# A change to a kernel

A Trainium2 kernel in raw Bass. Each change is traced through the code before it is run; then its result is given, and at the end why.

## The inputs

From the reference program:

~~~python
D_MODEL = 1024
BATCH = 1
SEQ = 512
DEPTH = 1
MIX_WIDTH = D_MODEL
RET_HEADS = 4
RET_DK = MIX_WIDTH // 2 // RET_HEADS
RET_DV = MIX_WIDTH // 2 // RET_HEADS
RET_CHUNK = 128
ATT_HEADS = 4
ATT_DH = MIX_WIDTH // 2 // ATT_HEADS
DILATED_CONFIGS = ((128, 1), (512, 4), (2048, 16))
ATT_BLOCK = 128
ROPE_THETA = 10000.0
N_EXPERTS = 32
TOP_K = 4
D_EXPERT = D_MODEL
SWIGLU_LIMIT = 7.0
SWIGLU_ALPHA = 1.702
MOE_BLOCK = 128
NORM_EPS = 1e-5
IN_SIZES = (RET_HEADS * RET_DK, RET_HEADS * RET_DK, RET_HEADS * RET_DV, RET_HEADS * RET_DV,
            ATT_HEADS * ATT_DH, ATT_HEADS * ATT_DH, ATT_HEADS * ATT_DH)
D_IN = sum(IN_SIZES)
D_CAT = RET_HEADS * RET_DV + ATT_HEADS * ATT_DH
kernel_name = "hybrid_retention_dilated_moe_block"
_drawn_inputs = setup_inputs
def setup_inputs(seed: int = 0) -> dict:
    key = jax.random.key(seed)
    ks = jax.random.split(key, 12)
    f32 = jnp.float32
    nrm = lambda k, shape, scale: jax.random.normal(k, shape, f32) * scale
    return {
        "x": nrm(ks[0], (BATCH, SEQ, D_MODEL), 1.0),
        "norm_mix_g": 1.0 + nrm(ks[1], (DEPTH, D_MODEL), 0.02),
        "w_in": nrm(ks[2], (DEPTH, D_MODEL, D_IN), D_MODEL ** -0.5),
        "w_out": nrm(ks[3], (DEPTH, D_CAT, D_MODEL), D_CAT ** -0.5),
        "norm_ffn_g": 1.0 + nrm(ks[4], (DEPTH, D_MODEL), 0.02),
        "w_router": nrm(ks[5], (DEPTH, D_MODEL, N_EXPERTS), D_MODEL ** -0.5),
        "b_router": nrm(ks[6], (DEPTH, N_EXPERTS), 0.01),
        "w_gate_up": nrm(ks[7], (DEPTH, N_EXPERTS, D_MODEL, 2 * D_EXPERT), D_MODEL ** -0.5),
        "b_gate_up": nrm(ks[8], (DEPTH, N_EXPERTS, 2 * D_EXPERT), 0.01),
        "w_down": nrm(ks[9], (DEPTH, N_EXPERTS, D_EXPERT, D_MODEL), D_EXPERT ** -0.5),
        "b_down": nrm(ks[10], (DEPTH, N_EXPERTS, D_MODEL), 0.01),
        "norm_final_g": 1.0 + nrm(ks[11], (D_MODEL,), 0.02),
    }
def setup_inputs(seed=0):
    import zlib
    import numpy as np
    out = dict(_drawn_inputs(seed))
    spreads = {}
    factors = {'b_gate_up': 8.0, 'b_down': 8.0, 'norm_final_g': 2.828}
    for name, (base, spread) in spreads.items():
        noise = np.random.default_rng([zlib.crc32(name.encode()), seed]).standard_normal(out[name].shape)
        drawn = base * np.exp(spread * noise) if base else spread * noise
        out[name] = __import__('jax').numpy.asarray(drawn.astype(out[name].dtype))
    for name, factor in factors.items():
        out[name] = (out[name] * factor).astype(out[name].dtype)
    return out
~~~

## The kernel

This version passes the check below. Parts that the changes do not touch are left out, as marked.

~~~python
import concourse.bass as bass
from concourse import mybir
import math
import numpy as np
F32 = mybir.dt.float32
F32R = mybir.dt.float32r
U32 = mybir.dt.uint32
I32 = mybir.dt.int32
ALU = mybir.AluOpType
ACT = mybir.ActivationFunctionType
AX = mybir.AxisListType
P = 128
S = 512
D = 1024
NC = S // P
KD = D // P
H = 4
DH = 128
GW = H * DH
E = 32
TOPK = 4
EPS = 1e-5
LIMIT = 7.0
# ... lines 24 to 27 left out
KU = 4
UW = 512
UNIT = KU * UW
RAW = 4
# ... lines 32 to 35 left out
MW = 1024
# ... lines 37 to 40 left out
U_OUT = 2 * NG
U_MOE = U_OUT + 4
U_GU = 8
U_DN = 4
U_E = U_GU + U_DN
U_LOOP = U_MOE + U_GU
# ... lines 47 to 50 left out
C_TRI = C_ID + P
C_ONE = C_TRI + P
C_IOTA = C_ONE + P
C_TOK = C_IOTA + E
C_OFF = C_TOK + NC
C_SEL = C_OFF + 4
# ... lines 57 to 59 left out
C_SMALL = C_NUM + 1
# ... lines 61 to 73 left out
def constants():
# ... lines 75 to 86 left out
    pair = np.arange(3 * E)
# ... lines 88 to 110 left out
def build(nc, x, norm_mix_g, w_in, w_out, norm_ffn_g, w_router, b_router,
# ... lines 112 to 119 left out
    def place(offset, name, cols, dt=F32):
        t = nc.alloc_sbuf_tensor_at(name, [P, *cols], dt, offset=offset)
        return t, (offset + int(np.prod(cols)) * 4 + 31) // 32 * 32
# ... lines 123 to 127 left out
    cst, o = place(o, "cst", [C_SMALL])
# ... lines 129 to 137 left out
    area = (o + 63) // 64 * 64
    K = 1024
    hT_hi, _ = place(area, "hT_hi", [KD, S], F32R)
    hT_lo, _ = place(area + 16 * K, "hT_lo", [KD, S], F32R)
    qT, _ = place(area + 32 * K, "qT", [H, S])
    kT, _ = place(area + 40 * K, "kT", [H, S])
    avt, _ = place(area + 48 * K, "avt", [NC, GW])
    rvt, _ = place(area + 56 * K, "rvt", [NC, GW])
    rgt, _ = place(area + 64 * K, "rgt", [NC, GW])
    cat_att, _ = place(area + 72 * K, "cat_att", [NC, GW])
    rot, _ = place(area + 80 * K, "rot", [2, GW])
    rtmp, _ = place(area + 84 * K, "rtmp", [GW])
    prob, _ = place(area + 86 * K, "prob", [3, S])
    probT, _ = place(area + 92 * K, "probT", [S])
    mix, o = place(area + 94 * K, "mix", [M_SMALL])
    assert o <= nc.sbuf_usable_end, (o, nc.sbuf_usable_end)
    raw_a, _ = place(area + 80 * K, "raw_a", [UNIT])
    raw_b, _ = place(area + 94 * K, "raw_b", [UNIT])
    squares0, _ = place(area + 32 * K, "squares0", [NC, D])
    catT_hi, _ = place(area, "catT_hi", [KD, S], F32R)
    catT_lo, _ = place(area + 16 * K, "catT_lo", [KD, S], F32R)
    cat_ret, _ = place(area + 48 * K, "cat_ret", [NC, GW])
    st0, _ = place(area + 86 * K, "st0", [1280])
    st1, _ = place(area + 80 * K, "st1", [1280])
    decay23, _ = place(area + 94 * K, "decay23", [2, S])
    decay01, _ = place(area + 98 * K, "decay01", [2, S])
    rT, _ = place(area + 48 * K, "rT", [KD, S])
    hn, _ = place(area + 32 * K, "hn", [NC, D])
    g_row, _ = place(area + 64 * K, "g_row", [D])
# ... lines 167 to 171 left out
    masks, o = place(o, "masks", [NC, E], F32R)
    tri_r, o = place(o, "tri_r", [P], F32R)
    ones_r, o = place(o, "ones_r", [P], F32R)
    pair_gate, o = place(o, "pair_gate", [NC, E])
    pair_pos, o = place(o, "pair_pos", [NC, E])
    prod, _ = place(area + 70 * K, "prod", [NC * TOPK, E])
# ... lines 178 to 182 left out
    squares, _ = place(area + 88 * K, "squares", [D])
    slots, o = place(area, "slots", [S])
    has, o = place(o, "has", [NC, P], F32R)
    pairs, o = place(o, "pairs", [NC, E + 2, 8])
    pair, o = place(o, "pair", [NC, 8], F32R)
    tab, o = place(o, "tab", [E + 1, 4])
    tab_over, o = place(o, "tab_over", [4])
# ... lines 190 to 196 stand in the diff
    ov_eq, o = place(o, "ov_eq", [3 * E])
    ovt, o = place(o, "ovt", [3 * E])
    ov_out, o = place(o, "ov_out", [2])
    ov_int, o = place(o, "ov_int", [2], I32)
    assert o <= area + 24 * K
    wlo3, _ = place(area + 64 * K, "wlo3", [UNIT], F32R)
    xT_hi, _ = place(area + 24 * K, "xT_hi", [KD, P], F32R)
    xT_lo, _ = place(area + 28 * K, "xT_lo", [KD, P], F32R)
    bdn_raw, _ = place(area + 48 * K, "bdn_raw", [D])
# ... lines 206 to 213 stand in the diff
    assert o <= nc.sbuf_usable_end, (o, nc.sbuf_usable_end)
    xg, _ = place(area + 48 * K, "xg", [D])
    act, _ = place(area + 52 * K, "act", [D])
    actT_hi, _ = place(area + 56 * K, "actT_hi", [KD, P], F32R)
    actT_lo, _ = place(area + 60 * K, "actT_lo", [KD, P], F32R)
    y, _ = place(area + 72 * K, "y", [D])
# ... lines 220 to 227 stand in the diff
    y_lo, _ = place(area + 36 * K, "y_lo", [D], F32R)
    ps = nc.alloc_psum_tensor("ps", [P, 8, UW], F32)
    ident = cst[:, C_ID:C_ID + P]
    ones = cst[:, C_ONE:C_ONE + P]
    def sem(name):
        return nc.alloc_semaphore(name)
    raw_full = [sem(f"raw_full{r}") for r in range(RAW)]
    moe_full = [sem(f"moe_full{r}") for r in range(RAW_E)]
    hi_done, lo_done = sem("hi_done"), sem("lo_done")
    used = sem("units_used")
    x_in = [sem(f"x_in{c}") for c in range(NC)]
    cst_in, mix_in, gmix_in = sem("cst_in"), sem("mix_in"), sem("gmix_in")
    slots_in, pairs_init, ones_s = sem("slots_in"), sem("pairs_cleared"), sem("ones_ready")
# ... lines 241 to 247 stand in the diff
    dve = sem("vector_chain")
# ... lines 249 to 258 left out
    x1_s = sem("residual_added")
# ... lines 260 to 262 left out
    logit_s, mask_s, pos_s = sem("logits_ready"), sem("masks_ready"), sem("positions_ready")
# ... lines 264 to 277 stand in the diff
    act_tr, aT_hi, aT_lo = sem("act_transposed"), sem("actT_hi"), sem("actT_lo")
    y_s = sem("y_ready")
# ... lines 280 to 282 left out
                                          sem("last_rows_summed"))
# ... lines 284 to 292 stand in the diff
    wout_v = w_out[0].rearrange("(k p) (g c) -> p g k c", p=P, c=UW)
# ... lines 294 to 318 left out
    with block as block:
        @block.sync
        def _(sp):
            def load(n, i, source):
                if last_in_slot(n) is not None:
                    sp.wait_ge(lo_done, i * U_E + (last_in_slot(n) + 1))
                elif n >= U_MOE:
                    sp.wait_ge(r_pv, H)
                    sp.wait_ge(rot_tr, 16)
                sp.dma_start(raw_unit(slot_of(n), KU if n < U_MOE else KM), source).then_inc(full(n)[0], 16)
            def gate_up_source(e, u):
# ... lines 330 to 335 stand in the diff
            for n in range(1, U_LOOP):
                if n == U_MOE + RAW_E:
                    for c in range(NC):
                        sp.wait_ge(x1_s, NC + c + 1)
                        sp.dma_start(acc_rows[c * P:(c + 1) * P, :], x1[:, c, :]).then_inc(x1_out, 16)
                    for c in range(NC):
                        sp.wait_ge(hn_s, c + 1)
                        sp.dma_start(h_rows[c * P:(c + 1) * P, :], hn[:, c, :]).then_inc(hn_out, 16)
                if n < U_MOE:
# ... lines 345 to 357 stand in the diff
            for c in range(NC):
                sp.dma_start(x1[:, c, :], acc_rows[c * P:(c + 1) * P, :]).then_inc(x_back[c], 16)
            sp.wait_ge(ov_s, 32)
            sp.wait_ge(lo_done, U_ALL)
            total = sp.value_load(ov_total[0:1, 0:1], min_val=0, max_val=NOVER)
            with sp.If(total > 0):
# ... lines 364 to 369 stand in the diff
                                src = gate_up_source(bass.ds(e, 1), u)
                            else:
                                src = down_source(bass.ds(e, 1), u - U_GU)
                            sp.dma_start(raw_unit(u % RAW, KM), src.rearrange("p e k c -> p (e k) c")).then_inc(v_full[u % RAW], 16)
            for c in range(NC):
                sp.wait_ge(f_out, c + 1)
                sp.dma_start(out[0, c * P:(c + 1) * P, :], x1[:, c, :]).then_inc(stored, 16)
            sp.wait_ge(stored, 16 * NC)
        @block.gpsimd
        def _(pl):
            chain = [0]
            def link(ins):
# ... lines 382 to 387 stand in the diff
            pl.dma_start(decay23[:, :, :], decay_d[:, 2 * S:4 * S].rearrange("p (h m) -> p h m", h=2)).then_inc(dec23_in, 16)
            pl.wait_ge(c_tr, H)
            with nc.allow_non_contiguous_dma(reason="rows of 128 bytes, and 1024 gains onto partitions"):
                pl.dma_start(wr[:, :, :], w_router[0].rearrange("(k p) e -> p k e", p=P)).then_inc(router_in, 16)
                pl.dma_start(gffn[:, :], norm_ffn_g[0].rearrange("(k p) -> p k", p=P)).then_inc(router_in, 16)
                pl.dma_start(br[:, :], b_router[0:1, :].to_broadcast([P, E])).then_inc(router_in, 16)
            pl.wait_ge(r_cat, H)
            pl.dma_start(g_row[:, :], norm_ffn_g[0:1, :].to_broadcast([P, D])).then_inc(ffn_g_in, 16)
            pl.wait_ge(ffn_g_in, 16)
            pl.wait_ge(cst_in, 16)
            nc.gpsimd.tensor_copy(tri_r[:, :], cst[:, C_TRI:C_TRI + P]).then_inc(ones_s, 1)
            nc.gpsimd.tensor_copy(ones_r[:, :], ones).then_inc(ones_s, 1)
            for c in range(NC):
                pl.wait_ge(x1_s, NC + c + 1)
                nc.gpsimd.tensor_tensor(hn[:, c, :], x1[:, c, :], g_row[:, :], ALU.mult).then_inc(hn_gain, 1)
            pl.wait_ge(logit_s, 2)
            pl.dma_start(slots[:, :], slots_d).then_inc(slots_in, 16)
# ... lines 405 to 413 stand in the diff
                nc.gpsimd.tensor_copy(pair[:, :, 0:4], pairs[:, :, bass.ds(e, 1), 0:4].rearrange("p c e f -> p c (e f)"))
                pl.drain()
                for c in range(NC):
                    last = nc.gpsimd.tensor_scalar(has[:, c, :], numbers, pair[:, c, 3:4].bitcast(F32),
                                                   None, ALU.is_equal)
                last.then_inc(done, 1)
            def store_table(rows, done):
                nc.gpsimd.tensor_tensor(rows, slot_sums[:, :], cst[:, C_OFF:C_OFF + 4], ALU.add)
                pl.drain()
                nc.gpsimd.tensor_tensor(rows[:, 1:2], rows[:, 1:2], rows[:, 2:3], ALU.add).then_inc(done, 1)
            def expert_rows(e):
                return tab[:, bass.ds(e, 1), :].rearrange("p e f -> p (e f)")
            def gather(rows, done):
                nc.gpsimd.tensor_copy(idx_gather[:, 0:1], rows[:, 0:1])
                pl.drain()
                pl.indirect_dma_start(out=xg[:, :], out_offset=None, in_=h_rows,
                                      in_offset=bass.IndirectOffsetOnAxis(ap=idx_gather[:, 0:1], axis=0),
# ... lines 431 to 435 left out
            def scatter_rows(source, done):
# ... lines 437 to 449 stand in the diff
            pl.wait_ge(last_pair, 1)
            find_slots(2, slots[:, 0:P], has_s)
# ... lines 452 to 462 stand in the diff
            scatter_rows(x1[:, 0, :], scattered)
# ... lines 464 to 466 left out
            with pl.Fori(0, E - 2) as i:
# ... lines 468 to 475 stand in the diff
                gather(expert_rows(i + 3), gathered)
                pl.wait_ge(y_s, i + 2)
                pl.wait_ge(scattered, i * 16 + 16)
                scatter(expert_rows(i), scattered)
            pl.wait_ge(y_s, E)
            pl.wait_ge(scattered, 16 * (E - 1))
            scatter(expert_rows(E - 2), scattered)
            pl.wait_ge(used, U_ALL - U_DN)
# ... lines 484 to 488 left out
            with pl.If(total > 0):
                pl.wait_ge(used, U_ALL)
                pl.wait_ge(has_tr, 1)
                pl.wait_ge(yhi_s, 1)
                with pl.Fori(0, NOVER) as i:
# ... lines 494 to 500 stand in the diff
                        store_table(tab_over[:, :], v_tab)
                        gather(tab_over[:, :], v_gather)
                        pl.wait_ge(v_add, i * NC + NC)
        @block.scalar
        def _(act_e):
            def hi(n, i=0):
                act_e.wait_ge(*full(n, i))
                if n >= SPLIT:
                    act_e.wait_ge(used, i * U_E + units_before_split(n))
                nc.scalar.activation(whi_slot(n), raw_slot(slot_of(n)), ACT.Copy).then_inc(hi_done, 1)
# ... lines 511 to 536 left out
            for b in range(8 * NG):
# ... lines 538 to 557 left out
                if 20 <= b < 20 + NC * H:
# ... lines 559 to 561 left out
                    nc.scalar.activation(prob[:, j % 3, 0:kw], prob[:, j % 3, 0:kw], ACT.Exp, scale=SCALE,
                                         bias=small[:, 5, j:j + 1]).then_inc(a_exp, 1)
# ... lines 564 to 580 left out
            for h in range(H):
                act_e.wait_ge(c_tr, h + 1)
                nc.scalar.activation(catT_hi[:, H + h, :], ps[:, 6 + h % 2, :], ACT.Copy).then_inc(c_hi, 1)
# ... lines 584 to 586 left out
            for h in range(H):
                act_e.wait_ge(c_tr, H + h + 1)
# ... lines 589 to 594 stand in the diff
                nc.scalar.activation(rT[:, 4 * g:4 * g + 4, c * P:(c + 1) * P],
                                     ps[:, 4 + t % 2, :].rearrange("p (j t) -> p j t", j=4), ACT.Copy).then_inc(rT_s, 1)
# ... lines 597 to 599 left out
            for c in range(NC):
                act_e.wait_ge(x1_s, NC + c + 1)
# ... lines 602 to 605 left out
                store_residual(NC + c)
# ... lines 607 to 614 stand in the diff
                    act_e.wait_ge(top_s, 1)
                    nc.scalar.activation(gates[:, :, :], gates[:, :, :], ACT.Exp).then_inc(gexp_s, 1)
                act_e.wait_ge(hn_gain, c + 1)
                nc.scalar.activation(hn[:, c, :], hn[:, c, :], ACT.Copy, scale=small[:, 3, c:c + 1]).then_inc(hn_s, 1)
            def sigmoid(e, i=0):
                act_e.wait_ge(used, i * U_E + (U_MOE + U_GU // 2 if e == 0 else U_LOOP + (e - 1) * U_E + U_GU // 2))
# ... lines 621 to 624 left out
            def tokens_hi(e, i=0):
                act_e.wait_ge(x_tr, i + (e + 1))
                nc.scalar.activation(xT_hi[:, :, :].rearrange("p k t -> p (k t)"),
                                     ps[:, 6:8, :].rearrange("p b t -> p (b t)"), ACT.Copy).then_inc(x_hi, 1)
            def features_hi(e, i=0, into=actT_hi):
                act_e.wait_ge(act_tr, i + (e + 1))
                nc.scalar.activation(into[:, :, :].rearrange("p k t -> p (k t)"),
                                     ps[:, 6:8, :].rearrange("p b t -> p (b t)"), ACT.Copy).then_inc(aT_hi, 1)
            def gated_rows(column, rows_out, units):
                act_e.wait_ge(used, units)
                act_e.wait_ge(scattered, rows_out)
                act_e.wait_ge(tab_s, column + 1)
                nc.scalar.activation(y[:, :], ps[:, 4:6, :].rearrange("p b t -> p (b t)"), ACT.Copy,
                                     scale=tab[:, bass.ds(column, 1), 1]).then_inc(y_s, 1)
            def copy_table(e, i=0):
# ... lines 640 to 657 stand in the diff
            hi(26)
            hi(27)
# ... lines 660 to 667 stand in the diff
                    act_e.dma_start(ov_lists[0:1, k, :], ov_int[0:16, k:k + 1]).then_inc(ov_s, 16)
            with act_e.Fori(0, E - 2) as i:
# ... lines 670 to 675 left out
                sigmoid(1, i)
# ... lines 677 to 684 stand in the diff
            hi(30, i)
# ... lines 686 to 736 left out
        def _(v):
            chain = [0]
            def link(ins):
                chain[0] += 1
                ins.then_inc(dve, 1)
                v.wait_ge(dve, chain[0])
# ... lines 743 to 791 left out
            def decayed(h):
# ... lines 793 to 802 left out
                for kc in range(NC):
                    bank, off = st_bank[kc]
# ... lines 805 to 917 left out
            with nc.allow_low_precision(reason="sums of at most a one are exact"):
                nc.vector.tensor_reduce(out=masks[:, :, :], in_=onehot[:, :, :].rearrange("p (c k) e -> p c e k", c=NC),
                                        op=ALU.add, axis=AX.X).then_inc(mask_s, 1)
# ... lines 921 to 925 left out
            link(nc.vector.tensor_tensor(prod[:, :, :], onehot[:, :, :],
                                         gates[:, :, :].rearrange("p c k -> p (c k)").unsqueeze(2).to_broadcast([P, NC * TOPK, E]),
                                         ALU.mult))
            link(nc.vector.tensor_reduce(out=pair_gate[:, :, :], in_=prod[:, :, :].rearrange("p (c k) e -> p c e k", c=NC),
                                         op=ALU.add, axis=AX.X))
            v.wait_ge(pairs_init, 1)
# ... lines 932 to 942 stand in the diff
                    v.wait_ge(pair_tr, e)
                link(nc.vector.tensor_copy(pair[:, :, 0:4], pairs[:, :, e, 0:4]))
                for c in range(NC):
# ... lines 946 to 953 stand in the diff
            def gate_glu(e, i=0):
                v.wait_ge(sig_s, i + (e + 1))
                nc.vector.tensor_tensor(sig[:, :], ps[:, 0:2, :].rearrange("p b t -> p (b t)"), sig[:, :], ALU.mult).then_inc(glu_s, 1)
            def clamp_lin(e, i=0):
                v.wait_ge(used, i * U_E + (U_MOE + U_GU if e == 0 else U_LOOP + (e - 1) * U_E + U_GU))
                nc.vector.tensor_scalar(lin[:, :], ps[:, 2:4, :].rearrange("p b t -> p (b t)"), LIMIT + 1.0, 1.0 - LIMIT,
                                        ALU.min, ALU.max).then_inc(lin_s, 1)
            def activated(e, i=0):
                v.wait_ge(glu_s, i + (e + 1))
                v.wait_ge(lin_s, i + (e + 1))
                nc.vector.scalar_tensor_tensor(out=act[:, :], in0=sig[:, :], scalar=GATED_MAX, in1=lin[:, :], op0=ALU.min,
                                               op1=ALU.mult).then_inc(act_s, 1)
            def tokens_lo(e, i=0):
                v.wait_ge(x_hi, i + (e + 1))
                nc.vector.tensor_tensor(xT_lo[:, :, :].rearrange("p k t -> p (k t)"),
                                        ps[:, 6:8, :].rearrange("p b t -> p (b t)"),
                                        xT_hi[:, :, :].rearrange("p k t -> p (k t)").bitcast(F32),
                                        ALU.subtract).then_inc(x_lo, 1)
            def features_lo(e, i=0, hi_part=actT_hi, into=actT_lo):
                v.wait_ge(aT_hi, i + (e + 1))
                nc.vector.tensor_tensor(into[:, :, :].rearrange("p k t -> p (k t)"),
# ... lines 975 to 983 stand in the diff
                lo(n)
# ... lines 985 to 990 left out
            v.wait_ge(counts_s, 1)
# ... lines 992 to 1052 left out
            v.wait_ge(total_s, 1)
            total = v.value_load(ov_total[0:1, 0:1], min_val=0, max_val=NOVER)
            v.sem_inc(v_act, 1)
            with v.If(total > 0):
                with v.Fori(0, NOVER) as i:
                    with v.If(i < total):
                        v.wait_ge(v_tr, i * 2 + 1)
                        nc.vector.tensor_copy(xT32[:, :, :].rearrange("p k t -> p (k t)"),
                                              ps[:, 6:8, :].rearrange("p b t -> p (b t)")).then_inc(v_xT, 1)
                        v.wait_ge(v_sig, i + 1)
# ... lines 1063 to 1071 stand in the diff
                        nc.vector.tensor_copy(actT32[:, :, :].rearrange("p k t -> p (k t)"),
                                              ps[:, 6:8, :].rearrange("p b t -> p (b t)")).then_inc(v_aT, 1)
                        for c in range(NC):
                            v.wait_ge(v_out, i * NC + (c + 1))
                            v.wait_ge(x_back[c], 16)
                            nc.vector.tensor_tensor(x1[:, c, :], x1[:, c, :],
                                                    ps[:, 2 * (c % 2):2 * (c % 2) + 2, :].rearrange("p b t -> p (b t)"),
                                                    ALU.add).then_inc(v_add, 1)
# ... lines 1080 to 1101 left out
        def _(pe):
            mm = nc.tensor.matmul
# ... lines 1104 to 1107 left out
            def unit_chunk(n, out_ap, x_hi_of, x_lo_of, first, opened, closed):
                if first:
                    hi_ready(n)
                for k in range(KU):
                    w_hi_ap, _ = unit_part(n, k)
# ... lines 1113 to 1116 left out
                for k in range(KU):
                    _, w_lo_ap = unit_part(n, k)
# ... lines 1119 to 1188 left out
            def ret_scores(h):
# ... lines 1190 to 1194 left out
                for kc in range(NC):
                    bank, off = st_bank[kc]
# ... lines 1197 to 1232 left out
            def transpose_cat(q):
                src, bank = (cat_att, 6 + q % 2) if q < H else (cat_ret, 4 + q % 2)
# ... lines 1235 to 1249 left out
            def out_project(n, c):
# ... lines 1251 to 1257 left out
                k0 = KU * (1 - part)
# ... lines 1259 to 1299 left out
            route(2 * NC - 1)
# ... lines 1301 to 1316 stand in the diff
                if e > 1:
                    pe.wait_ge(aT_hi, i + (e - 1))
                    pe.wait_ge(aT_lo, i + (e - 1))
                for j in range(KD):
                    last = nc.tensor.transpose(ps[:, 6 + j // 4, (j % 4) * P:(j % 4 + 1) * P], xg[:, j * P:(j + 1) * P], ident)
                last.then_inc(x_tr, 1)
            def features(e, i=0, last_one=False):
# ... lines 1324 to 1329 left out
                    pe.wait_ge(x_lo, i + (e + 2))
# ... lines 1331 to 1373 stand in the diff
                pe.wait_ge(aT_lo, i + (e + 1))
                pe.wait_ge(y_s, i + (e + 1))
# ... lines 1376 to 1378 left out
            pe.wait_ge(tab_raw, 1)
            table(1)
            tokens(0)
            pe.wait_ge(counts_s, 1)
            gate_up(U_MOE, 0)
            pe.wait_ge(x_lo, 1)
            tokens(1)
# ... lines 1386 to 1391 stand in the diff
            features(E - 1, last_one=True)
            down_units(U_ALL - 2 * U_DN, E - 2, (2, 3))
            pe.wait_ge(gate4_s, 1)
            pe.wait_ge(glu_s, E)
# ... lines 1396 to 1408 left out
            with pe.If(total > 0):
# ... lines 1410 to 1412 left out
                with pe.Fori(0, NOVER) as i:
                    with pe.If(i < total):
                        def whole_matrix(q, x_t, biased):
                            for u in range(4 * q, 4 * q + 4):
                                pe.wait_ge(v_full[u % RAW], i * (16 * U_E // RAW) + 16 * (u // RAW + 1))
                                for k in range(KM):
                                    kk = KM * (u % 4) + k
                                    for half in range(2):
                                        col = k * MW + half * UW
                                        last = mm(ps[:, 2 * q + half, :], x_t[:, kk, :], raw[:, u % RAW, col:col + UW],
                                                  start=(kk == 0 and not biased), stop=(kk == KD - 1))
                                last.then_inc(v_free, 1)
                        pe.wait_ge(v_has, i + 1)
                        for c in range(NC):
                            last = nc.tensor.transpose(ps[:, 2, c * P:(c + 1) * P], has[:, c, :].bitcast(F32), ident)
                        last.then_inc(v_htr, 1)
                        for c in range(NC):
# ... lines 1430 to 1436 stand in the diff
                        pe.wait_ge(v_xT, i + 1)
# ... lines 1438 to 1444 stand in the diff
                        for j in range(KD):
                            last = nc.tensor.transpose(ps[:, 6 + j // 4, (j % 4) * P:(j % 4 + 1) * P], act[:, j * P:(j + 1) * P], ident)
                        last.then_inc(v_tr, 1)
                        pe.wait_ge(v_aT, i + 1)
                        whole_matrix(2, actT32, False)
                        pe.wait_ge(v_y, i + 1)
                        for c in range(NC):
                            if c >= 2:
                                pe.wait_ge(v_add, i * NC + (c - 1))
# ... lines 1454 to 1495 left out
~~~

## The check

Each version is built for the chip and then run in the instruction-level simulator with its race detector on. The run must end, and the outputs must be finite and agree with the reference within bounds. A version can fail by a data race, a semaphore race, a deadlock, NaN or inf, wrong values, a read of memory that it has not written, or a refusal by the build. The simulator fills memory that was never written with NaN and refuses most reads of bytes that still belong to an earlier tile.

## Change 1, to the kernel above

~~~diff
--- before.py
+++ after.py
@@ -190,7 +190,9 @@
     slot_sums, o = place(o, "slot_sums", [4])
     slot_row, o = place(o, "slot_row", [P])
     assert o <= area + 12 * K
-    bias, _ = place(area + 12 * K, "bias", [2 * D], F32R)
+    bias_g, _ = place(area + 12 * K, "bias_g", [D])
+    bias_l, _ = place(area + 16 * K, "bias_l", [D])
+    bias_over, _ = place(area + 12 * K, "bias_over", [2 * D])
     counts, o = place(area + 20 * K, "counts", [E])
     ovf, o = place(o, "ovf", [3 * E])
     ovr, o = place(o, "ovr", [3 * E])
@@ -206,8 +208,9 @@
     bdn, _ = place(area + 60 * K, "bdn", [D], F32R)
     whi3, _ = place(area + 32 * K, "whi3", [UNIT], F32R)
     sig, _ = place(area + 40 * K, "sig", [MW])
-    sel_gu, _ = place(area + 44 * K, "sel_gu", [P], F32R)
-    bias_raw, _ = place(area + 52 * K, "bias_raw", [2 * D])
+    row_l, _ = place(area + 44 * K, "row_l", [D])
+    row_g, o = place(area + 102 * K, "row_g", [D])
+    assert o <= nc.sbuf_usable_end, (o, nc.sbuf_usable_end)
     gain_row, _ = place(area + 88 * K, "gain_row", [D])
     gate4, _ = place(area + 92 * K, "gate4", [NC, 4, E])
     gateT, o = place(area + 102 * K, "gateT", [S], F32R)
@@ -220,8 +223,7 @@
     lin, _ = place(area + 76 * K, "lin", [MW])
     xT32, _ = place(area + 24 * K, "xT32", [KD, P])
     actT32, _ = place(area + 56 * K, "actT32", [KD, P])
-    hasT_over, o = place(area + 44 * K + 4 * P, "hasT_over", [S])
-    assert o <= area + 48 * K
+    hasT_over, _ = place(area + 64 * K, "hasT_over", [S])
     hasT, o = place(area + 104 * K, "hasT", [S], F32R)
     assert o <= nc.sbuf_usable_end, (o, nc.sbuf_usable_end)
     y_hi, _ = place(area + 32 * K, "y_hi", [D], F32R)
@@ -241,7 +243,7 @@
     pairs_s, has_s, pair_tr, tab_raw, tab_s = (sem("pairs_ready"), sem("slots_of_expert"), sem("table_product"),
                                                sem("table_read"), sem("table_ready"))
     last_pair, gather_free = sem("last_pair_copied"), sem("gather_free")
-    counts_s, bias_hi, total_s = sem("counts_ready"), sem("bias_hi_ready"), sem("total_ready")
+    counts_s, total_s = sem("counts_ready"), sem("total_ready")
     sq, var_s, root_s, rstd_s = sem("squares"), sem("variance"), sem("root"), sem("rstd")
     xT_tr = sem("x_transposed")
     hThi_s, hTlo_s = sem("hT_hi_ready"), sem("hT_lo_ready")
@@ -264,14 +266,15 @@
     top_s, gexp_s = sem("top_ready"), sem("gate_exp")
     a_read, a_rden = sem("att_scores_read"), sem("att_row_sums")
     v_chain = sem("over_vector_chain")
-    bias_in, bias_one, bias_zero, bias_s = sem("bias_in"), sem("bias_plus_one"), sem("bias_rows_cleared"), sem("bias_ready")
+    bias_in, bias_gate, bias_lin = sem("bias_rows_in"), sem("gate_bias_in_psum"), sem("lin_bias_in_psum")
+    gate_all, lin_all = sem("gate_bias_on_all_partitions"), sem("lin_bias_on_all_partitions")
     ov_s = sem("overflow_listed")
     gate4_s, gate_zero, gate_tr, gateT_hi, gateT_lo = (sem("gates_copied"), sem("gate_rows_cleared"), sem("gates_transposed"),
                                                        sem("gateT_hi_ready"), sem("gateT_lo_ready"))
     bdn_in, bdn_zero, bdn_hi, bdn_s = sem("down_bias_in"), sem("down_bias_cleared"), sem("down_bias_hi"), sem("down_bias_ready")
     ov_num = sem("overflow_numbered")
     pool = sem("pool_chain")
-    sel_gu_s = sem("select_gate_up")
+    xg_zero, bias_go = sem("rows_cleared"), sem("bias_may_be_written")
     gathered, scattered = sem("gathered"), sem("scattered")
     x_tr, x_hi, x_lo = sem("tokens_transposed"), sem("tokens_hi"), sem("tokens_lo")
     sig_s, glu_s, lin_s, act_s = sem("sigmoid_ready"), sem("glu_gated"), sem("lin_clamped"), sem("act_ready")
@@ -284,9 +287,9 @@
     f_sum, f_sq, f_var, f_root, f_out, stored = (sem("final_sum"), sem("final_squares"), sem("final_variance"),
                                          sem("final_root"), sem("final_rows"), sem("outputs_stored"))
     v_full = [sem(f"over_raw_full{r}") for r in range(RAW)]
-    v_has, v_table, v_raw, v_tab, v_free, v_sel, v_gather, v_tr, v_xT, v_sig, v_act, v_aT, v_y, v_out, v_add, v_hasT, v_htr = (
+    v_has, v_table, v_raw, v_tab, v_free, v_bias, v_gather, v_tr, v_xT, v_sig, v_act, v_aT, v_y, v_out, v_add, v_hasT, v_htr = (
         sem("over_slots"), sem("over_table_product"), sem("over_table_read"), sem("over_table"),
-        sem("over_raw_free"), sem("over_select"), sem("over_gathered"), sem("over_transposed"),
+        sem("over_raw_free"), sem("over_bias_in"), sem("over_gathered"), sem("over_transposed"),
         sem("over_tokens"), sem("over_sigmoid"), sem("over_act"), sem("over_actT"),
         sem("over_y"), sem("over_rows"), sem("over_added"), sem("over_hasT"), sem("over_slots_transposed"))
     win_v = w_in[0].rearrange("(k p) (g c) -> p g k c", p=P, c=UW)
@@ -330,6 +333,11 @@
                 return wgu_v[:, e, u // 4, KM * (u % 4):KM * (u % 4) + KM, :]
             def down_source(e, u):
                 return wdn_v[:, e, KM * u:KM * u + KM, :]
+            def load_bias_rows(e, i):
+                sp.wait_ge(gate_all, i + e)
+                sp.dma_start(row_g[0:1, :], b_gate_up[0, bass.ds(i + e, 1), 0:D]).then_inc(bias_in, 16)
+                sp.wait_ge(lin_all, i + e)
+                sp.dma_start(row_l[0:1, :], b_gate_up[0, bass.ds(i + e, 1), D:2 * D]).then_inc(bias_in, 16)
             load(0, 0, mixer_source(0))
             for c in range(NC):
                 sp.dma_start(x1[:, c, :], x[0, c * P:(c + 1) * P, :]).then_inc(x_in[c], 16)
@@ -345,13 +353,17 @@
                     load(n, 0, mixer_source(n))
                 else:
                     load(n, 0, gate_up_source(0, n - U_MOE))
-            with sp.Fori(0, E - 1) as i:
+            def load_round(i):
                 for u in range(U_E):
                     if u < U_GU:
                         src = gate_up_source(bass.ds(i + 1, 1), u)
                     else:
                         src = down_source(bass.ds(i, 1), u - U_GU)
                     load(U_LOOP + u, i, src.rearrange("p e k c -> p (e k) c"))
+            with sp.Fori(0, E - 2) as i:
+                load_bias_rows(2, i)
+                load_round(i)
+            load_round(E - 2)
             for u in range(U_DN):
                 load(U_ALL - U_DN + u, 0, down_source(E - 1, u))
             sp.wait_ge(scattered, 16 * E)
@@ -364,6 +376,8 @@
                 with sp.Fori(0, NOVER) as i:
                     with sp.If(i < total):
                         e = sp.value_load(ov_lists[0:1, 0, bass.ds(i, 1)], min_val=0, max_val=E - 1)
+                        sp.wait_ge(v_free, i * U_E + RAW)
+                        sp.dma_start(bias_over[0:1, :], b_gate_up[0, bass.ds(e, 1), :]).then_inc(v_bias, 16)
                         for u in range(U_E):
                             sp.wait_ge(v_free, i * U_E + (u + 1))
                             if u < U_GU:
@@ -382,6 +396,18 @@
                 chain[0] += 1
                 ins.then_inc(pool, 1)
                 pl.wait_ge(pool, chain[0])
+            def spread_gate_bias(e, i=0):
+                pl.wait_ge(bias_in, 16 if e == 0 else i * 32 + 32 * (e + 1))
+                if e > 0:
+                    pl.wait_ge(bias_gate, i + e)
+                    pl.sem_inc(bias_go, 1)
+                nc.gpsimd.partition_broadcast(bias_g[:, :], row_g[0:1, :]).then_inc(gate_all, 1)
+            def spread_lin_bias(e, i=0):
+                pl.wait_ge(bias_in, i * 32 + 32 * (e + 1))
+                if e > 0:
+                    pl.wait_ge(bias_lin, i + e)
+                    pl.sem_inc(bias_go, 1)
+                nc.gpsimd.partition_broadcast(bias_l[:, :], row_l[0:1, :]).then_inc(lin_all, 1)
             pl.wait_ge(a_prob, NC * H)
             pl.dma_start(decay01[:, :, :], decay_d[:, 0:2 * S].rearrange("p (h m) -> p h m", h=2)).then_inc(dec01_in, 16)
             pl.wait_ge(rot_s, 16)
@@ -405,9 +431,9 @@
             link(nc.gpsimd.memset(pairs[:, :, :, :].rearrange("p c e f -> p (c e f)"), -1.0))
             nc.gpsimd.tensor_copy(pairs[:, :, 0:E, 0], cst[:, C_TOK:C_TOK + NC].unsqueeze(2).to_broadcast([P, NC, E])
                                   ).then_inc(pairs_init, 1)
-            link(nc.gpsimd.memset(xg[:, :], 0.0))
-            nc.gpsimd.memset(bias[2 * E:P, :].bitcast(F32), 0.0).then_inc(bias_zero, 1)
-            pl.wait_ge(bias_zero, 1)
+            spread_gate_bias(0)
+            nc.gpsimd.memset(xg[:, :], 0.0).then_inc(xg_zero, 1)
+            pl.wait_ge(xg_zero, 1)
             nc.gpsimd.memset(gate4[:, :, 3, :], 0.0).then_inc(gate_zero, 1)
             pl.wait_ge(gate_zero, 1)
             def find_slots(e, numbers, done):
@@ -437,13 +463,10 @@
                 pl.indirect_dma_start(out=acc_rows, out_offset=bass.IndirectOffsetOnAxis(ap=idx_scatter[:, 0:1], axis=0),
                                       in_=source, in_offset=None,
                                       bounds_check=S - 1, oob_is_err=False, compute_op=ALU.add).then_inc(done, 16)
-            def select(tile, column):
-                return nc.gpsimd.tensor_copy(tile[:, :], cst[:, bass.ds(C_SEL + column, 1)].to_broadcast([P, P]))
             pl.wait_ge(tab_raw, 1)
             store_table(expert_rows(0), tab_s)
             pl.wait_ge(hn_out, 16 * NC)
             gather(expert_rows(0), gathered)
-            select(sel_gu, 0).then_inc(sel_gu_s, 1)
             pl.wait_ge(tab_raw, 2)
             store_table(expert_rows(1), tab_s)
             pl.wait_ge(has_s, 2)
@@ -452,11 +475,12 @@
             pl.wait_ge(x_tr, 1)
             pl.wait_ge(gathered, 16)
             gather(expert_rows(1), gathered)
+            spread_lin_bias(0)
             pl.wait_ge(tab_raw, 3)
             store_table(expert_rows(2), tab_s)
             find_slots(3, slots[:, 0:P], has_s)
-            pl.wait_ge(used, U_LOOP)
-            select(sel_gu, 1).then_inc(sel_gu_s, 1)
+            spread_gate_bias(1)
+            spread_lin_bias(1)
             pl.wait_ge(x1_out, 16 * NC)
             nc.gpsimd.tensor_copy(idx_scatter[:, 0:1], cst[:, C_OFF:C_OFF + 1])
             pl.drain()
@@ -468,8 +492,8 @@
                 pl.wait_ge(tab_raw, i + 4)
                 store_table(expert_rows(i + 3), tab_s)
                 find_slots(i + 4, slots[:, 0:P], has_s)
-                pl.wait_ge(used, i * U_E + (U_LOOP + U_GU))
-                select(sel_gu, i + 2).then_inc(sel_gu_s, 1)
+                spread_gate_bias(2, i)
+                spread_lin_bias(2, i)
                 pl.wait_ge(x_tr, i + 3)
                 pl.wait_ge(gathered, i * 16 + 48)
                 pl.sem_inc(gather_free, 1)
@@ -494,7 +518,6 @@
                     with pl.If(i < total):
                         e = pl.value_load(ov_lists[0:1, 0, bass.ds(i, 1)], min_val=0, max_val=E - 1)
                         first = pl.value_load(ov_lists[0:1, 1, bass.ds(i, 1)], min_val=0, max_val=S - P)
-                        select(sel_gu, e).then_inc(v_sel, 1)
                         nc.gpsimd.tensor_copy(slot_row[:, :], slots[:, bass.ds(first, P)])
                         find_slots(e, slot_row[:, :], v_has)
                         pl.wait_ge(v_raw, i + 1)
@@ -589,6 +612,7 @@
                 nc.scalar.activation(catT_hi[:, h, :], ps[:, 4 + h % 2, :], ACT.Copy).then_inc(c_hi, 1)
             hi(17)
             hi(18)
+            act_e.dma_start(row_g[0:1, :], b_gate_up[0, 0:1, 0:D]).then_inc(bias_in, 16)
             def store_residual(t):
                 g, c = divmod(t, NC)
                 act_e.wait_ge(r_tr, t + 1)
@@ -607,8 +631,6 @@
             act_e.wait_ge(var_s, 2)
             nc.scalar.activation(small[:, 2, 0:NC], small[:, 1, 0:NC], ACT.Sqrt).then_inc(root_s, 1)
             act_e.wait_ge(logit_s, 2)
-            for r in (0, E):
-                act_e.dma_start(bias_raw[r:r + E, :], b_gate_up[0]).then_inc(bias_in, 16)
             act_e.wait_ge(rstd_s, 2)
             for c in range(NC):
                 if c == NC // 2:
@@ -640,18 +662,31 @@
                 act_e.wait_ge(pair_tr, i + (e + 1))
                 if e > 0:
                     act_e.wait_ge(tab_s, i + e)
-                nc.scalar.activation(slot_sums[:, :], ps[:, 3, 0:4], ACT.Copy).then_inc(tab_raw, 1)
+                nc.scalar.activation(slot_sums[:, :], ps[:, 4, 0:4], ACT.Copy).then_inc(tab_raw, 1)
+            def bias_to_gate(e, i=0):
+                act_e.wait_ge(gate_all, i + (e + 1))
+                act_e.wait_ge(*((glu_s, i + e) if e > 0 else (x1_s, 2 * NC)))
+                nc.scalar.activation(ps[:, 0:2, :].rearrange("p b t -> p (b t)"), bias_g[:, :], ACT.Copy).then_inc(bias_gate, 1)
+            def bias_to_lin(e, i=0):
+                act_e.wait_ge(lin_all, i + (e + 1))
+                act_e.wait_ge(*((lin_s, i + e) if e > 0 else (x1_s, 2 * NC)))
+                nc.scalar.activation(ps[:, 2:4, :].rearrange("p b t -> p (b t)"), bias_l[:, :], ACT.Identity,
+                                     bias=cst[:, C_ONE:C_ONE + 1]).then_inc(bias_lin, 1)
             act_e.sem_inc(y_s, 1)
+            bias_to_gate(0)
             copy_table(0)
             copy_table(1)
-            act_e.wait_ge(bias_one, 1)
-            nc.scalar.activation(bias[0:2 * E, :], bias_raw[0:2 * E, :], ACT.Copy).then_inc(bias_hi, 1)
             hi(20)
             tokens_hi(0)
             act_e.wait_ge(hn_out, 16 * NC)
+            act_e.wait_ge(bias_in, 16)
+            act_e.dma_start(row_l[0:1, :], b_gate_up[0, 0:1, D:2 * D]).then_inc(bias_in, 16)
             for n in (21, 22, 23):
                 hi(n)
             copy_table(2)
+            bias_to_lin(0)
+            act_e.dma_start(row_g[0:1, :], b_gate_up[0, 1:2, 0:D]).then_inc(bias_in, 16)
+            act_e.dma_start(row_l[0:1, :], b_gate_up[0, 1:2, D:2 * D]).then_inc(bias_in, 16)
             for n in (24, 25):
                 hi(n)
             sigmoid(0)
@@ -660,8 +695,10 @@
             act_e.wait_ge(sq, 2 * NC)
             act_e.dma_start(gain_row[:, :], norm_final_g.rearrange("(o d) -> o d", o=1).to_broadcast([P, D])).then_inc(fin_g_in, 16)
             hi(28)
+            bias_to_gate(1)
             hi(29)
             tokens_hi(1)
+            bias_to_lin(1)
             act_e.wait_ge(ov_num, 1)
             with nc.allow_non_contiguous_dma(reason="16 pairs of numbers onto one partition"):
                 for k in range(2):
@@ -677,8 +714,10 @@
                 for n in (34, 35, 36, 37):
                     hi(n, i)
                 tokens_hi(2, i)
+                bias_to_gate(2, i)
                 for n in (38, 39, 40):
                     hi(n, i)
+                bias_to_lin(2, i)
                 gated_rows(i, i * 16 + 16, i * U_E + (U_LOOP + U_E))
                 hi(41, i)
             i = E - 2
@@ -932,11 +971,11 @@
             link(nc.vector.tensor_copy(pairs[:, :, 0:E, 1].bitcast(F32R), pair_gate[:, :, :]))
             nc.vector.tensor_tensor(pairs[:, :, 0:E, 2], pair_gate[:, :, :], pairs[:, :, 0:E, 1], ALU.subtract)
             v.wait_ge(pos_s, 1)
-            link(nc.vector.scalar_tensor_tensor(out=pair_pos[:, :, :], in0=ps[:, 1, 0:NC * E].rearrange("p (c e) -> p c e", c=NC),
+            link(nc.vector.scalar_tensor_tensor(out=pair_pos[:, :, :], in0=ps[:, 5, 0:NC * E].rearrange("p (c e) -> p c e", c=NC),
                                                 scalar=1.0, in1=masks[:, :, :].bitcast(F32), op0=ALU.add, op1=ALU.mult))
             nc.vector.tensor_scalar(pairs[:, :, 0:E, 3], pair_pos[:, :, :], -1.0, None, ALU.add).then_inc(pairs_s, 1)
             v.wait_ge(pairs_s, 1)
-            nc.vector.tensor_copy(counts[:, :], ps[:, 2, 0:E]).then_inc(counts_s, 1)
+            nc.vector.tensor_copy(counts[:, :], ps[:, 5, NC * E:NC * E + E]).then_inc(counts_s, 1)
             v.wait_ge(slots_in, 16)
             for e in range(2):
                 if e:
@@ -946,8 +985,6 @@
                     last = nc.vector.tensor_scalar(has[:, c, :], slots[:, 0:P], pair[:, c, 3:4].bitcast(F32), None, ALU.is_equal)
                 last.then_inc(has_s, 1)
             nc.vector.tensor_copy(pairs[:, :, E + 1, 0:4], pairs[:, :, E - 1, 0:4]).then_inc(last_pair, 1)
-            v.wait_ge(bias_in, 32)
-            nc.vector.tensor_scalar(bias_raw[0:2 * E, D:2 * D], bias_raw[0:2 * E, D:2 * D], 1.0, None, ALU.add).then_inc(bias_one, 1)
             v.wait_ge(gate_zero, 1)
             nc.vector.tensor_copy(gate4[:, :, 0:3, :], pair_gate[:, :, :].unsqueeze(2).to_broadcast([P, NC, 3, E])).then_inc(gate4_s, 1)
             lo(20)
@@ -975,9 +1012,6 @@
                                         ps[:, 6:8, :].rearrange("p b t -> p (b t)"),
                                         hi_part[:, :, :].rearrange("p k t -> p (k t)").bitcast(F32),
                                         ALU.subtract).then_inc(aT_lo, 1)
-            v.wait_ge(bias_hi, 1)
-            nc.vector.tensor_tensor(bias[E:2 * E, :], bias_raw[E:2 * E, :], bias[E:2 * E, :].bitcast(F32),
-                                    ALU.subtract).then_inc(bias_s, 1)
             tokens_lo(0)
             v.wait_ge(hn_gain, NC)
             for n in (21, 22, 23, 24, 25, 26):
@@ -1063,9 +1097,11 @@
                         nc.vector.tensor_tensor(sig[:, :], ps[:, 0:2, :].rearrange("p b t -> p (b t)"), sig[:, :],
                                                 ALU.mult).then_inc(v_chain, 1)
                         v.wait_ge(v_free, i * U_E + (RAW + U_GU))
-                        nc.vector.tensor_scalar(lin[:, :], ps[:, 2:4, :].rearrange("p b t -> p (b t)"), LIMIT + 1.0,
-                                                1.0 - LIMIT, ALU.min, ALU.max).then_inc(v_chain, 1)
-                        v.wait_ge(v_chain, i * 2 + 2)
+                        nc.vector.tensor_scalar(lin[:, :], ps[:, 2:4, :].rearrange("p b t -> p (b t)"), LIMIT,
+                                                -LIMIT, ALU.min, ALU.max).then_inc(v_chain, 1)
+                        v.wait_ge(v_chain, i * 3 + 2)
+                        nc.vector.tensor_scalar(lin[:, :], lin[:, :], 1.0, None, ALU.add).then_inc(v_chain, 1)
+                        v.wait_ge(v_chain, i * 3 + 3)
                         nc.vector.scalar_tensor_tensor(out=act[:, :], in0=sig[:, :], scalar=GATED_MAX, in1=lin[:, :],
                                                        op0=ALU.min, op1=ALU.mult).then_inc(v_act, 1)
                         v.wait_ge(v_tr, i * 2 + 2)
@@ -1301,16 +1337,17 @@
             pe.wait_ge(mask_s, 1)
             pe.wait_ge(ones_s, 2)
             every = masks[:, :, :].rearrange("p c e -> p (c e)")
-            mm(ps[:, 1, 0:NC * E], tri_r[:, :], every, start=True, stop=False)
+            mm(ps[:, 5, 0:NC * E], tri_r[:, :], every, start=True, stop=False)
             for c in range(1, NC):
-                last = mm(ps[:, 1, c * E:NC * E], ones_r[:, :], every[:, 0:(NC - c) * E], start=False, stop=(c == NC - 1))
-            for c in range(NC):
-                last = mm(ps[:, 2, 0:E], ones_r[:, :], masks[:, c, :], start=(c == 0), stop=(c == NC - 1))
+                last = mm(ps[:, 5, c * E:NC * E], ones_r[:, :], every[:, 0:(NC - c) * E], start=False, stop=(c == NC - 1))
+            for c in range(NC):
+                last = mm(ps[:, 5, NC * E:NC * E + E], ones_r[:, :], masks[:, c, :], start=False, stop=(c == NC - 1),
+                          skip_group_check=True)
             last.then_inc(pos_s, 1)
             def table(e, i=0):
                 pe.wait_ge(has_s, i + (e + 1))
                 for c in range(NC):
-                    last = mm(ps[:, 3, 0:4], has[:, c, :], pair[:, c, 0:4], start=(c == 0), stop=(c == NC - 1))
+                    last = mm(ps[:, 4, 0:4], has[:, c, :], pair[:, c, 0:4], start=(c == 0), stop=(c == NC - 1))
                 last.then_inc(pair_tr, 1)
             def tokens(e, i=0):
                 pe.wait_ge(gathered, i * 16 + 16 * (e + 1))
@@ -1331,43 +1368,35 @@
                 for j in range(KD):
                     last = nc.tensor.transpose(ps[:, 6 + j // 4, (j % 4) * P:(j % 4 + 1) * P], act[:, j * P:(j + 1) * P], ident)
                 last.then_inc(act_tr, 1)
-            def add_bias(bank, col):
-                mm(ps[:, bank, :], sel_gu[:, :], bias[:, col:col + UW], start=True, stop=False)
             def unit_matmuls(n, i, k0, bank, x_hi_t, x_lo_t, started):
                 hi_ready(n, i)
                 for k in range(KM):
                     for half in range(2):
                         w_hi_ap, _ = unit_part(n, 2 * k + half)
-                        mm(ps[:, bank + half, :], x_hi_t[:, k0 + k, :], w_hi_ap, start=k0 + k == 0 and not started, stop=False)
-                        mm(ps[:, bank + half, :], x_lo_t[:, k0 + k, :], w_hi_ap, start=False, stop=False)
+                        mm(ps[:, bank + half, :], x_hi_t[:, k0 + k, :], w_hi_ap, start=k0 + k == 0 and not started, stop=False,
+                           skip_group_check=started)
+                        mm(ps[:, bank + half, :], x_lo_t[:, k0 + k, :], w_hi_ap, start=False, stop=False,
+                           skip_group_check=started)
                 lo_ready(n, i)
                 for k in range(KM):
                     for half in range(2):
                         _, w_lo_ap = unit_part(n, 2 * k + half)
-                        last = mm(ps[:, bank + half, :], x_hi_t[:, k0 + k, :], w_lo_ap, start=False, stop=k0 + k == KD - 1)
+                        last = mm(ps[:, bank + half, :], x_hi_t[:, k0 + k, :], w_lo_ap, start=False, stop=k0 + k == KD - 1,
+                                  skip_group_check=started)
                 last.then_inc(used, 1)
             def gate_up(n0, e, i=0, more=True):
-                pe.wait_ge(sel_gu_s, i + (e + 1))
                 pe.wait_ge(x_hi, i + (e + 1))
                 pe.wait_ge(x_lo, i + (e + 1))
-                if e == 0:
-                    pe.wait_ge(bias_s, 1)
-                    pe.wait_ge(bias_zero, 1)
-                if e > 0:
-                    pe.wait_ge(glu_s, i + e)
-                for half in range(2):
-                    add_bias(half, half * UW)
+                pe.wait_ge(bias_gate, i + (e + 1))
                 for u in range(U_GU):
                     if u == 2 and e > 0:
                         features(e - 1, i)
-                        pe.wait_ge(lin_s, i + e)
                     if u == 2 and more:
+                        if e > 0:
+                            pe.wait_ge(y_s, i + e)
                         table(e + 2, i)
                     if u == 4:
-                        if more:
-                            pe.wait_ge(tab_raw, i + (e + 3))
-                        for half in range(2):
-                            add_bias(2 + half, D + half * UW)
+                        pe.wait_ge(bias_lin, i + (e + 1))
                     unit_matmuls(n0 + u, i, KM * (u % 4), 2 * (u // 4), xT_hi, xT_lo, True)
             def down_units(n0, e, units, i=0, a_hi=actT_hi, a_lo=actT_lo):
                 pe.wait_ge(aT_hi, i + (e + 1))
@@ -1386,6 +1415,7 @@
             with pe.Fori(0, E - 2) as i:
                 gate_up(U_LOOP, 1, i)
                 tokens(2, i)
+                pe.wait_ge(tab_raw, i + 4)
                 down_units(U_LOOP + U_GU, 0, range(U_DN), i)
             gate_up(U_LOOP, 1, E - 2, more=False)
             down_units(U_ALL - 2 * U_DN, E - 2, (0, 1))
@@ -1430,7 +1460,7 @@
                             last = mm(ps[:, 3, 0:4], has[:, c, :], pair[:, c, 0:4], start=(c == 0), stop=(c == NC - 1))
                         last.then_inc(v_table, 1)
                         pe.wait_ge(v_gather, i * 16 + 16)
-                        pe.wait_ge(v_sel, i + 1)
+                        pe.wait_ge(v_bias, i * 16 + 16)
                         for j in range(KD):
                             last = nc.tensor.transpose(ps[:, 6 + j // 4, (j % 4) * P:(j % 4 + 1) * P], xg[:, j * P:(j + 1) * P], ident)
                         last.then_inc(v_tr, 1)
@@ -1438,7 +1468,8 @@
                         pe.wait_ge(v_tab, i + 1)
                         pe.wait_ge(v_hasT, i + 1)
                         for half in range(4):
-                            add_bias(half, half * UW)
+                            mm(ps[:, half, :], cst[0:1, C_ONE:C_ONE + P], bias_over[0:1, half * UW:(half + 1) * UW],
+                               start=True, stop=False)
                         for q in range(2):
                             whole_matrix(q, xT32, True)
                         pe.wait_ge(v_act, i + 2)
~~~

### Trace

1. The diff, in order.
 - SBUF: `bias` becomes `bias_g` (12K–16K), `bias_l` (16K–20K) and `bias_over` (12K–20K); `row_l` is 44K–48K, `row_g` 102K–106K; `hasT_over` moves to 64K.
 - Semaphores: the selection and bias-preparation ones go; `bias_gate`, `bias_lin`, `gate_all`, `lin_all`, `xg_zero`, `bias_go`, `v_bias` arrive.
 - SP: `load_bias_rows`, `load_round`, loop trips E-2 plus one; overflow loads `bias_over`.
 - Pool: `spread_gate_bias`, `spread_lin_bias` replace `select`.
 - ACT: DMAs of rows 0 and 1, `bias_to_gate`, `bias_to_lin`; `copy_table` reads bank 4.
 - DVE: positions and counts read bank 5; bias arithmetic goes; overflow clamp gains a step.
 - PE: positions and counts in bank 5, table in bank 4, `add_bias` removed, gate and linear matmuls all start=False.

2. Space. `row_g` ends at area+102K+4096 = area+106K; `hasT` already ended at 104K+2048 = area+106K. The limit is unchanged. Net semaphores: seven added, six removed. The total is not printed.

3. Does `row_g` overwrite live bytes? It covers `gateT` and `hasT`. Its last read is the broadcast for expert 31, then `gate_all` 32, `bias_gate` 32, and PE's gate_up of expert 31. PE's final gate work follows that in program order; the writers of `gateT` and `hasT` are left out. Its first write is issued on ACT after `c_tr` reached 8, downstream of the mixer. `mix`'s length is left out.

4. `row_l` lies inside `hn` (32K–48K). The first DMA into it follows `act_e.wait_ge(hn_out, 16 * NC)`, so the copies out have landed. `sig` is 40K–44K, so the two only touch. `bias_g` and `bias_l` lie on `catT_hi`/`catT_lo`; Pool writes after `logit_s` 2, which needs the projections. Closed.

5. `bias_in` by hand. ACT: row_g of expert 0 gives 16; row_l follows ACT's wait for 16 and gives 32. After `bias_to_lin(0)`, which needs `lin_all` 1 and hence 32, two DMAs are in flight to 64. Could a partial sum pass a wait? The Trainium skill, in its DMA page, warns that an intermediate value does not show which bytes landed. Pool waits for 64 in both `spread_gate_bias(1)` and `spread_lin_bias(1)`, the full total. SP at i=0 waits `gate_all` 2 and `lin_all` 2, then reaches 96; Pool waits i*32+96. At i=15: `gate_all` 17, wait 576 = 32*18. At i=29, expert 31: 29*32+96 = 1024 = 32*32. No wait can be met by another transfer.

6. Overwrite of rows and spread tiles. row_g for expert i+2 waits `gate_all` i+2, so the previous broadcast is complete; row_l likewise. `bias_g` is rewritten after `bias_gate` i+e, ACT's read. `bias_go` is only incremented.

7. Does start=False add onto the bias? The Trainium skill's PSUM page says ScalarE writes leave the written-bits alone, and a matmul without `first_mm` adds only where the bit is set, warning that a nonzero seed is unsafe otherwise. Banks 0–3 therefore need set bits on all 512 columns. The old code put positions in bank 1, counts in bank 2 and the table in bank 3, each with start=True, which would clear them; the diff moves all three to 5 and 4. During the MoE, gate_up never issues start=True on 0–3, and the token and activation transposes use 6 and 7, down 4 and 5. The first bits come from the mixer's last matmuls there; `out_project` and the router's bank are left out. The `x1_s` 2*NC wait in both bias functions agrees with full-width residual products in these banks, and r_tr and c_tr use 4–7. Nothing printed clears them before the last gate_up.

8. Counts: `ps[:, 5, NC*E:NC*E+E]` with start=False after the positions' start=True. That start cleared the whole bank, so c=0 overwrites columns 128–159 and c=1..3 add. Positions' own later matmuls add where bits were set. Right. DVE reads after `pos_s`, and down overwrites bank 5 only after `counts_s`.

9. Bank 4 shared by table and down. In gate_up(1, i) PE waits `y_s` i+1: one initial increment plus i gated_rows, so expert i-1's sums are read. `copy_table` gives `tab_raw` i+4, awaited before down_units. For table(2), `has_s` 3 comes from Pool after `tab_raw` 2. i=0: 1 and 4; i=29: 30 and 33. Down restarts its banks with start=True.

10. Bank conflicts of the new ACT writes. `bias_to_gate(2, i)` waits `glu_s` i+2, DVE's last read of banks 0–1, itself after half the gate_up; PE then uses 4–7. `bias_to_lin` waits `lin_s`. PE's dropped `glu_s` and `lin_s` waits are implied by `bias_gate` and `bias_lin`. For e=0, `x1_s` 8 closes DVE's residual reads, and ACT has earlier waited `top_s`.

11. Deadlock in the prologue. bias_to_gate(0) needs Pool's spread, which needs only bias_in 16. `bias_to_lin(0)` follows copy_table(2), whose table PE issues at u==2, before the `bias_lin` wait at u==4. Pool's `spread_lin_bias(0)` precedes its `tab_raw` 3 wait and needs row_l, issued by ACT before copy_table(2). `bias_to_gate(1)` needs `glu_s` 1, produced after sigmoid(0), and the 64 already issued. No cycle.

12. Loop. SP at i waits `lin_all` i+2, which depends on ACT's bias_to_lin of expert i, done in trip i-2 after unit 40+12(i-2) = 16+12i, loaded in SP's trip i-1 (14+12i to 25+12i). PE's table behind Pool's preceding `tab_raw` needs units 14+12i and 15+12i, also loaded. DVE's loop order is left out, but `sigmoid(1, i)` sits before bias_to_gate in ACT. No printed cycle.

13. Overflow. `bias_over` is loaded at v_free i*12+4, when the last trip's `whole_matrix` matmuls finished. The chain counts 2 then 3 per trip match three increments; clamping at ±7 and then adding 1 equals clamping at 8 and -6. `hasT_over` sits on `wlo3`, dead by then; its hidden writer is not printed.

14. Operands. ACT writes fp32 to PSUM, legal; Identity with the column of ones yields b+1 for the shifted clamp. The K=1 fp32 matmul has [1,128] and [1,512]. partition_broadcast touches SBUF only; the Trainium skill does not say more about that call. The xg memset keeps its own completion wait.

15. Weighing: the riskiest access is ACT seeding banks 0–3 for start=False matmuls. Moving positions, counts and table to 5 and 4 closes it, apart from the unprinted mixer lines. Every other suspicion closed. The forecast is a pass.

Verdict before the run: it passes the check (chance of passing: 77 in 100).

### Result

The version passed the check. It also gave the right result on a Trainium2 chip.

## Why change 1 passed

A near version failed with a data race:

~~~text
RaceCondition: Single-core race (core 0)
WRITE(bias_row_130) without proper synchronization with prior op WRITE(kT_66) which is Activation instruction #102, but this WRITE is only synchronized with Activation instructions through #101. The current op is SDMA packets on HWDGE queue of SP (qSPDynamicHW) engines 0 (#23 on engine 0).
Prior Instruction I-1059 : ACT Activation wait:S[rot_transposed]>=15 out=[dt.float32@kT_66_set+256:[[2048, 128], [512, 4], [1, 128]]] in=[dt.float32@ps_set+2048:[[4096, 128], [1, 512]], 0, 1, 0] func=ActivationFunctionType.Copy  update:S[rot_stored]++1
[cut]
~~~

From that version to this one (the hunks that bear on the fault; 10 others are left out):

~~~diff
--- before.py
+++ after.py
@@ -209,5 +209,7 @@
     whi3, _ = place(area + 32 * K, "whi3", [UNIT], F32R)
     sig, _ = place(area + 40 * K, "sig", [MW])
-    bias_row, _ = place(area + 44 * K, "bias_row", [D])
+    row_l, _ = place(area + 44 * K, "row_l", [D])
+    row_g, o = place(area + 102 * K, "row_g", [D])
+    assert o <= nc.sbuf_usable_end, (o, nc.sbuf_usable_end)
     gain_row, _ = place(area + 88 * K, "gain_row", [D])
     gate4, _ = place(area + 92 * K, "gate4", [NC, 4, E])
@@ -332,10 +334,9 @@
             def down_source(e, u):
                 return wdn_v[:, e, KM * u:KM * u + KM, :]
-            def load_bias_rows(e, i=0):
-                if e > 0:
-                    sp.wait_ge(bias_all, i + e)
-                for half in range(2):
-                    sp.dma_start(bias_row[32 * half:32 * half + 1, :],
-                                 b_gate_up[0, bass.ds(i + e, 1), half * D:(half + 1) * D]).then_inc(bias_in, 16)
+            def load_bias_rows(e, i):
+                sp.wait_ge(gate_all, i + e)
+                sp.dma_start(row_g[0:1, :], b_gate_up[0, bass.ds(i + e, 1), 0:D]).then_inc(bias_in, 16)
+                sp.wait_ge(lin_all, i + e)
+                sp.dma_start(row_l[0:1, :], b_gate_up[0, bass.ds(i + e, 1), D:2 * D]).then_inc(bias_in, 16)
             load(0, 0, mixer_source(0))
             for c in range(NC):
@@ -353,7 +354,4 @@
                 else:
                     load(n, 0, gate_up_source(0, n - U_MOE))
-                if n == U_MOE:
-                    load_bias_rows(0)
-            load_bias_rows(1)
             def load_round(i):
                 for u in range(U_E):
@@ -606,4 +613,5 @@
             hi(17)
             hi(18)
+            act_e.dma_start(row_g[0:1, :], b_gate_up[0, 0:1, 0:D]).then_inc(bias_in, 16)
             def store_residual(t):
                 g, c = divmod(t, NC)
@@ -673,7 +680,12 @@
             tokens_hi(0)
             act_e.wait_ge(hn_out, 16 * NC)
+            act_e.wait_ge(bias_in, 16)
+            act_e.dma_start(row_l[0:1, :], b_gate_up[0, 0:1, D:2 * D]).then_inc(bias_in, 16)
             for n in (21, 22, 23):
                 hi(n)
             copy_table(2)
+            bias_to_lin(0)
+            act_e.dma_start(row_g[0:1, :], b_gate_up[0, 1:2, 0:D]).then_inc(bias_in, 16)
+            act_e.dma_start(row_l[0:1, :], b_gate_up[0, 1:2, D:2 * D]).then_inc(bias_in, 16)
             for n in (24, 25):
                 hi(n)
~~~

The easiest break is putting a bias row into bytes the mixer still uses. `row_l` at `area + 44 * K` lies in the upper half of `kT` (`area + 40 * K`, 8 KiB) and inside `hn`. Here its first DMA is issued by ACT after `act_e.wait_ge(hn_out, 16 * NC)`: `hn`, which covers the same bytes, has been written and copied out by then, so the stores into `kT` are long past. `row_g` was placed at `area + 102 * K`, off the bytes of `kT` and `hn`; it shares that space with `gateT` and `hasT`. Later refills wait on `gate_all` and `lin_all`.

The near version kept one `bias_row` at `area + 44 * K`, and SP loaded it at `if n == U_MOE: load_bias_rows(0)`. For e = 0 that function had no wait. The message names the pair: the SP DMA into `bias_row_130` against the ACT store into `kT_66`, Activation #102, which waits `rot_transposed` >= 15; SP was ordered only through #101. SP's order came from the `lo_done` wait in `load(18)`, which follows ACT's `hi(14)` and not ACT's next instruction, the store into `kT`.

The deciding rule is the message's: a write over reused bytes must be ordered after the other engine's earlier write. The seeding of banks 0–3 also holds: a skill page says a start=False matmul adds only where written-bits are set, and before the overflow branch positions, counts and table no longer issue start=True there.

The trace in hindsight. The forecast was right. Step 4 decided it, quoting the `hn_out` wait that protects `row_l`, though it named `hn` and not `kT`; step 7 closed the other large risk.

False: step 10, "itself after half the gate_up; PE then uses 4–7". After the gate half, units 4 to 7 go to `2 * (u // 4)` = banks 2–3. The conclusion stands: banks 0–1 are not touched, and in the loop `tokens_hi(2, i)` precedes `bias_to_gate(2, i)`, so PE has already left gate_up.

Steps 2, 3, 7, 12 and 13 rested partly on left-out lines, so step 15's "Every other suspicion closed" said too much. The result settles space, the writers of `gateT` and `hasT`, the DVE loop order and the mixer's written-bits for this run; the chip's right output supports the last. It does not show that the overflow branch ran.

To carry over. When a new DMA buffer is placed over bytes that an earlier phase used, name each earlier tensor there and check that the issuing engine waits on something that follows its last write and read, not merely on a semaphore of the engine that feeds that writer.
